# A change to a kernel

A Trainium2 kernel in raw Bass. Each change is traced through the code before it is run; then its result is given, and at the end why.

## The inputs

From the reference program:

~~~python
D_MODEL = 2048
BATCH = 1
SEQ = 256
DEPTH = 1
GRID_W = 64
MIX_WIDTH = D_MODEL
NA_WIDTH = D_MODEL // 4
NA_HEAD_DIM = 64
NA_HEADS = NA_WIDTH // NA_HEAD_DIM
NA_WIN_ROWS = 8
NA_WIN_COLS = 16
RW_WIDTH = 3 * D_MODEL // 8
RW_HEAD_DIM = 64
RW_HEADS = RW_WIDTH // RW_HEAD_DIM
DECAY_LORA = 64
ICLR_LORA = 64
GATE_LORA = 128
RET_WIDTH = MIX_WIDTH - NA_WIDTH - RW_WIDTH
RET_HEAD_DIM = 128
RET_HEADS = RET_WIDTH // RET_HEAD_DIM
RET_CHUNK = 128
NA_IN_COLS = 3 * NA_WIDTH
RW_IN_COLS = 3 * RW_WIDTH + 2 * DECAY_LORA + 2 * ICLR_LORA + GATE_LORA
RET_IN_COLS = 4 * RET_WIDTH
IN_COLS = NA_IN_COLS + RW_IN_COLS + RET_IN_COLS
D_FF = 4 * D_MODEL
NORM_EPS = 1e-6
LNX_EPS = 64e-5
kernel_name = 'hybrid_natten_rwkv7_retention_encoder'
_drawn_inputs = setup_inputs
def setup_inputs(seed: int = 0) -> dict:
    key = jax.random.key(seed)
    ks = jax.random.split(key, 24)
    f32 = jnp.float32
    def nrm(k, shape, scale):
        return jax.random.normal(k, shape, f32) * scale
    def gain(k, shape, base=1.0):
        return base + 0.05 * jax.random.normal(k, shape, f32)
    return {
        'x': nrm(ks[0], (BATCH, SEQ, D_MODEL), 1.0),
        'pre_mix_g': gain(ks[1], (DEPTH, D_MODEL)),
        'w_in': nrm(ks[2], (DEPTH, D_MODEL, IN_COLS), D_MODEL ** -0.5),
        'na_rpb': nrm(ks[3], (DEPTH, NA_HEADS, 2 * NA_WIN_ROWS - 1, 2 * NA_WIN_COLS - 1), 0.5),
        'rw_mu_prev': jax.random.uniform(ks[4], (DEPTH, RW_IN_COLS), f32, 0.0, 0.5),
        'rw_mu_next': jax.random.uniform(ks[5], (DEPTH, RW_IN_COLS), f32, 0.0, 0.5),
        'rw_w0': jax.random.uniform(ks[6], (DEPTH, 2, RW_WIDTH), f32, -4.0, 1.0),
        'rw_w2': nrm(ks[7], (DEPTH, 2, DECAY_LORA, RW_WIDTH), 0.5 * DECAY_LORA ** -0.5),
        'rw_a0': nrm(ks[8], (DEPTH, 2, RW_WIDTH), 0.5),
        'rw_a2': nrm(ks[9], (DEPTH, 2, ICLR_LORA, RW_WIDTH), 0.5 * ICLR_LORA ** -0.5),
        'rw_k_k': gain(ks[10], (DEPTH, RW_WIDTH), 0.85),
        'rw_k_a': gain(ks[11], (DEPTH, RW_WIDTH), 1.0),
        'rw_r_k': nrm(ks[12], (DEPTH, RW_HEADS, RW_HEAD_DIM), 0.1),
        'rw_g2': nrm(ks[13], (DEPTH, GATE_LORA, RW_WIDTH), GATE_LORA ** -0.5),
        'rw_lnx_g': gain(ks[14], (DEPTH, RW_WIDTH)),
        'rw_lnx_b': nrm(ks[15], (DEPTH, RW_WIDTH), 0.02),
        'w_out': nrm(ks[16], (DEPTH, MIX_WIDTH, D_MODEL), MIX_WIDTH ** -0.5),
        'post_mix_g': gain(ks[17], (DEPTH, D_MODEL)),
        'pre_mlp_g': gain(ks[18], (DEPTH, D_MODEL)),
        'w_up': nrm(ks[19], (DEPTH, D_MODEL, D_FF), D_MODEL ** -0.5),
        'w_down': nrm(ks[20], (DEPTH, D_FF, D_MODEL), D_FF ** -0.5),
        'post_mlp_g': gain(ks[21], (DEPTH, D_MODEL)),
    }
def setup_inputs(seed=0):
    import zlib
    import numpy as np
    out = dict(_drawn_inputs(seed))
    spreads = {}
    factors = {'rw_w2': 2.84, 'rw_k_k': 4.04, 'rw_lnx_b': 5.356}
    for name, (base, spread) in spreads.items():
        noise = np.random.default_rng([zlib.crc32(name.encode()), seed]).standard_normal(out[name].shape)
        drawn = base * np.exp(spread * noise) if base else spread * noise
        out[name] = __import__('jax').numpy.asarray(drawn.astype(out[name].dtype))
    for name, factor in factors.items():
        out[name] = (out[name] * factor).astype(out[name].dtype)
    return out
~~~

## The kernel

This version passes the check below. Parts that the changes do not touch are left out, as marked.

~~~python
from contextlib import ExitStack
import math
import numpy as np
import concourse.bass as bass
from concourse import mybir
ALU = mybir.AluOpType
ACT = mybir.ActivationFunctionType
F32 = mybir.dt.float32
F32R = mybir.dt.float32r
AX_X = mybir.AxisListType.X
P = 128
T = 256
# ... lines 13 to 25 left out
C = 64
NC = T // C
LEVELS = [2, 4, 8, 16, 32]
EPS, LNX_EPS = 1e-6, 64e-5
DECAY = math.exp(-0.5)
# ... lines 31 to 59 left out
KEY_GAPS = 4
TURN_GAPS, TAIL_GAPS = KEY_GAPS + 2 * len(LEVELS), 3 * NC
# ... lines 62 to 89 left out
    table, at = {}, 0
# ... lines 91 to 94 left out
CST, CST_N = offsets(("ident", P), ("ones", P), ("bm", 4 * P), ("off", (len(LEVELS) + 1) * C), ("eye", C), ("keep", T))
LATE, LATE_N = offsets(("flip", P), ("win", GRID_W), ("cos", T), ("sin", T))
def constants():
# ... lines 98 to 119 left out
    off = np.stack([(j // (2 * m) == t // (2 * m)) & (j // m != t // m) for m in [1] + LEVELS], 1)
# ... lines 121 to 138 left out
def layer(nc, x, pre_mix_g, w_in, na_rpb, rw_mu_prev, rw_mu_next, rw_w0, rw_w2, rw_a0, rw_a2, rw_k_k, rw_k_a,
          rw_r_k, rw_g2, rw_lnx_g, rw_lnx_b, w_out, post_mix_g, pre_mlp_g, w_up, w_down, post_mlp_g,
          cst_d, late_d, decay_d, out):
    with ExitStack() as ctx:
# ... lines 143 to 154 left out
        small = sb("small", [P, 256])
# ... lines 156 to 163 left out
        bank = [psum[:, b] for b in range(8)]
# ... lines 165 to 201 left out
        cs = cut(X2, T)
        ce = cut(X2 + 256, T)
        e_inc = cut(X2 + 512, T)
# ... lines 205 to 215 left out
        gs = cut(GS, 2, C)
        state = cut(GS + 128, 2, C)
# ... lines 218 to 223 left out
        ar, bms, az, bkt, uv, ec = [], [], [], [], [], []
        for q, at in enumerate((Q0, Q1)):
            ar.append(cut(at, 2, NC, 3 * C))
            bms.append(cut(at + 1536, 4 * NC, P))
# ... lines 228 to 230 left out
            ec.append(small[:, 16 + 8 * q:24 + 8 * q].rearrange("p (d c) -> p d c", d=2))
# ... lines 232 to 273 left out
        q_s = cut(W_ + 4352, T)
        sts = cut(BK, TT, T)
        junk = cut(BK + 512, TT, P)
        v_tok = cut(BK + 768, TT, P)
        y_f = cut(1536, RET_CT, T)
        silu_s = cut(0, RET_CT, T)
        o_all = cut(LATE_W, RET_CT, TT, P)
        y_na = cut(X2 + 1536, NA_T // 3, T)
        u = cut(0, FF_T, T)
        x1 = cut(16384, TT, D)
        gains = cut(20480, D)
        relu_t = cut(22528, 2, 512)
        o_sb = cut(0, TT, D)
        y_sb = cut(0, TT, D)
        square_out = cut(8192, 2, TT, 2, HALF)
        token_scale = cut(23552, T)
        eps = small[:, 240:241]
        s = {n: sem(n) for n in (
            "x_in", "x_in_next", "ident_in", "consts_in", "vec_in", "lora_in", "g2_in", "bias_in", "table_in", "decay_in", "gain_in", "x_again", "out_written",
            "eps_set", "ss_done", "sq_done", "rs_done", "xn_ready", "xt_done", "h_hi", "h_lo",
            "vec_t", "vec_ready", "coef_ready",
            "hi_half", "lo_half", "gemm_half", "bank_free", "pad_free", "zs_ready",
# ... lines 296 to 302 stand in the diff
            "pt_done", "pt_ready", "o_done", "p_scaled", "y_na_ready",
            "silu_sig", "silu_ready", "gate_drained", "rot_in", "qk_ready", "vt_done", "v_tok_ready", "st_done", "st_ready",
            "ro_done", "ro_ready", "ret_ms", "ret_root", "ret_rs", "on_ready", "ont_done", "yf_ready", "y_hi", "y_lo", "yss_done", "ypart_done", "yroot_done", "yrs_done", "x1_ready", "hss_done", "hpart_done", "hroot_done", "hrs_done", "scale_done", "scale_ready", "up_scaled", "half_copied", "held_free",
            "relu_free", "uhi_done", "ulo_done", "o_ready",
            "dve_step")}
        raw_in = [sem(f"raw_in{r}") for r in range(RAW)]
        block = ctx.enter_context(nc.Block())
        def link(eng, counter, name, ins):
            counter[0] += 1
            ins.then_inc(s[name], 1)
            eng.wait_ge(s[name], counter[0])
        def run(pieces):
            for piece in pieces:
                piece()
        def nothing():
            pass
        def stage_a(gap, feed, tilde, products, level, chunk, starts, closing=(), tail=()):
            def turn(t):
                p = t % 2
                steps = [step for n in range(NC) for step in chunk(t - 1, 1 - p, n)] if t else [nothing] * 3 * NC
                early, between, behind = [()] * KEY_GAPS, [()] * 5, [()] * 5
                if t < RW_CT - 1:
# ... lines 325 to 327 left out
                    between = [(tl[1],), (), (), (), (tl[4],)]
# ... lines 329 to 335 left out
                products(t, p, steps[:KEY_GAPS], early)
                for n in range(len(LEVELS)):
                    level(t, p, n, steps[KEY_GAPS + 2 * n:KEY_GAPS + 2 * n + 2], between[n], behind[n])
# ... lines 339 to 342 left out
            for n in range(DENSE_GAPS):
                gap()
                if n in starts:
                    run(named[starts[n]])
            for t in range(RW_CT):
                turn(t)
            for n in range(NC):
                g, u, state = chunk(RW_CT - 1, 1, n)
# ... lines 351 to 353 left out
                run(closing[2 + 2 * n:4 + 2 * n])
                gap()
                state()
                run(tail[n:n + 1])
# ... lines 358 to 379 left out
        def backwards(tile, at):
            tokens = tile[:, at:at + GRID_W]
            steps = [list(pair) for pair in tokens.ap]
            last, count = steps[-1]
            return bass.AP(tensor=tokens.tensor, offset=tokens.offset + last * (count - 1),
                           ap=steps[:-1] + [[-last, count]])
# ... lines 386 to 414 left out
        def new_columns(matrix, d, n):
            axes = " ".join("pn"[:len(matrix.shape) - 1])
            split = matrix.rearrange(f"{axes} (b s t) -> {axes} b s t", s=2, t=LEVELS[n])
            return split[:, :, d] if len(matrix.shape) == 2 else split[:, :, :, d]
        def packed(view, n):
            axes = " ".join("pn"[:len(view.shape) - 1])
            return view.rearrange(f"{axes} (b t) -> {axes} b t", t=LEVELS[n])
        def raw_landed(eng, h):
            eng.wait_ge(raw_in[h % RAW], 16 * (h // RAW + 1))
        def chunks(view):
            return view.rearrange("p (c t) -> p c t", t=C)
# ... lines 426 to 485 left out
        def _(pool):
# ... lines 487 to 491 left out
            def feed(t):
                return [nothing] * 4
            def tilde(t, p):
# ... lines 495 to 504 left out
                def bonus():
                    pool.wait_ge(s["kd_ready"], 2 * t + 2)
                    pool.wait_ge(s["vb_done"], t)
                    pool.tensor_tensor(tmp, kd[:, 0], kd[:, 1], ALU.add).then_inc(s["kd_summed"], 1)
                    pool.tensor_copy(vst, zv[:, t]).then_inc(s["v_copied"], 1)
                def queries(d):
# ... lines 511 to 514 left out
                    a_ = ar[p][:, d]
                    pool.tensor_tensor(a_[:, :, 0:C], chunks(kkn), chunks(e_exc), ALU.mult)
                    pool.tensor_tensor(a_[:, :, C:2 * C], chunks(zr[:, t]), chunks(e_inc), ALU.mult).then_inc(
# ... lines 518 to 521 left out
                return [first, nothing, bonus_and_queries, lambda: key_rate(1), nothing, lambda: queries(1), nothing]
            def products(t, p, steps, early):
# ... lines 524 to 527 left out
                def first_inverse(d):
                    pool.wait_ge(s["bm_ready"], 4 * t + (2 * d + 2))
                    half = slice(d * NC, (d + 1) * NC)
                    if d == 0:
                        pool.wait_ge(s["query_ready"], 2 * t + 2)
                        for e in range(2):
                            h = slice(e * C, e * C + C)
                            last = pool.tensor_tensor(p1s[h, half], bms[p][h, e * NC:(e + 1) * NC, h],
# ... lines 536 to 540 left out
                    pool.tensor_tensor(zt[:, half], p1s[:, half], eye.unsqueeze(1).broadcast_to([P, NC, C]),
                                       ALU.add).then_inc(s["zt_first"], 1)
# ... lines 543 to 548 left out
                steps[0]()
                run(early[0])
# ... lines 551 to 553 left out
                for n in range(1, KEY_GAPS):
                    steps[n]()
                    run(early[n])
            def level(t, p, n, steps, between, behind):
                run(steps)
                run(between)
                run(behind)
            def chunk(b, q, n):
                def decay_state():
                    pool.wait_ge(s["s_ready"], 3 * b + n)
                    for d in range(2):
                        c = n if d == 0 else NC - 1 - n
                        last = pool.tensor_scalar(state_dec[:, d], state[:, d], ec[q][:, d, c:c + 1], None, ALU.mult)
                    last.then_inc(s["dec_ready"], 1)
                return decay_state if n in (1, 2) else nothing, nothing, nothing
            stage_a(nothing, feed, tilde, products, level, chunk, STARTS)
# ... lines 570 to 572 left out
            for h in range(NA_HEADS):
                b_h = bias[:, h].rearrange("p t (r c) -> p (t r) c", c=GRID_W)
                pool.tensor_tensor(b_h, b_h, win, ALU.add).then_inc(s["bias_ready"], 1)
            pool.wait_ge(s["y_added"], 2 * RW_CT)
# ... lines 577 to 596 left out
        def _(dve):
# ... lines 598 to 614 left out
            nxt(dve.tensor_scalar(small[:, 64:64 + RW_T], vect("mup"), -1.0, 1.0, ALU.mult, ALU.add))
            dve.tensor_tensor(small[:, 64:64 + RW_T], small[:, 64:64 + RW_T], vect("mun"), ALU.subtract).then_inc(
                s["coef_ready"], 1)
            dve.tensor_scalar(small[:, 32:32 + RW_CT], vect("ka"), -1.0, 1.0, ALU.mult, ALU.add)
# ... lines 619 to 632 left out
            def shift(g):
                tiles = group_tiles(g)
                dve.wait_ge(s["bank_free"], g + 1)
                for mu, at in (("mup", 0), ("mun", 2)):
                    for j, n in enumerate(tiles):
                        ct = RW_ORDER[n]
                        z = z_of(ct)
                        last = dve.scalar_tensor_tensor(z, zpad[:, g % 2, j, at:at + T], vect(mu)[:, ct:ct + 1], z,
                                                        ALU.mult, ALU.add)
# ... lines 642 to 667 left out
            def feed(t):
# ... lines 669 to 672 left out
                    nxt(dve.tensor_scalar(kk_ss, kk_ss, 1e-12, None, ALU.max))
                    nxt(dve.reciprocal(kk_ss, kk_ss))
                    dve.scalar_tensor_tensor(kkn, zk[:, t], small[:, 48 + t:49 + t], kk_ss, ALU.mult,
                                             ALU.mult).then_inc(s["kk_ready"], 1)
                return [nothing] * 3 + [kk_norm]
            def tilde(t, p):
                r_i = zr[:, t]
                def sums(d):
                    s_i = sig_w[:, d]
                    if t == 0 and d == 0:
                        dve.wait_ge(s["consts_in"], 16)
                    dve.wait_ge(s["lora_free"], 4 * t + (3 - 2 * d))
                    dve.wait_ge(s["exp_ready"], 6 * t + 3 * d)
                    dve.tensor_tensor_scan(cs, keep, s_i, 0.0, ALU.mult, ALU.add).then_inc(s["cum_ready"], 1)
                    dve.wait_ge(s["cum_ready"], 5 * t + (2 * d + 1))
                    if d == 0:
                        dve.tensor_tensor(ce, cs, s_i, ALU.subtract).then_inc(s["cum_ready"], 1)
                    else:
                        dve.tensor_tensor(chunks(ce), chunks(cs)[:, :, C - 1:C].broadcast_to([P, NC, C]), chunks(cs),
                                          ALU.subtract).then_inc(s["cum_ready"], 1)
                        dve.wait_ge(s["cum_ready"], 5 * t + 4)
# ... lines 694 to 701 stand in the diff
                    dve.scalar_tensor_tensor(k_[:, :, 0:C], chunks(bn), -1.0, chunks(e_inv), ALU.mult, ALU.mult)
                    dve.tensor_tensor(k_[:, :, C:2 * C], chunks(kd[:, d]), chunks(e_inv), ALU.mult).then_inc(
                        s["tilde_ready"], 1)
                return [nothing, lambda: sums(0), nothing, lambda: keys(0), lambda: sums(1), nothing, lambda: keys(1)]
            def products(t, p, steps, early):
                r_i, v_i = zr[:, t], zv[:, t]
                def bonus():
                    dve.wait_ge(s["kd_summed"], t + 1)
                    dve.scalar_tensor_tensor(tmp, tmp, vect("rk")[:, t:t + 1], r_i, ALU.mult, ALU.mult).then_inc(
                        s["bonus_in"], 1)
                def mask_products(d):
                    dve.wait_ge(s["bm_done"], 2 * t + (d + 1))
                    for e in range(2):
                        dve.tensor_tensor(bms[p][:, (2 * d + e) * NC:(2 * d + e + 1) * NC],
                                          bank[4 + e].rearrange("p (c t) -> p c t", t=P),
                                          bm_mask[:, d, e].unsqueeze(1).broadcast_to([P, NC, P]),
                                          ALU.mult).then_inc(s["bm_ready"], 1)
                def first_inverse(d):
                    half = slice(d * NC, (d + 1) * NC)
                    if d:
                        dve.wait_ge(s["bm_ready"], 4 * t + 4)
                        for e in range(2):
                            h, o = slice(e * C, e * C + C), slice((1 - e) * C, (2 - e) * C)
                            last = dve.tensor_tensor(p1s[o, half], bms[p][h, (2 + e) * NC:(3 + e) * NC, h],
# ... lines 726 to 738 left out
                steps[0]()
                gap()
                run(early[0])
# ... lines 742 to 744 left out
                steps[1]()
                first_transposed(0)
                gap()
                run(early[1])
                take_bonus()
                first_transposed(1)
                steps[2]()
                gap()
                run(early[2])
                steps[3]()
                gap()
                run(early[3])
            def level(t, p, n, steps, between, behind):
                def take_p(d):
                    half, new = slice(d * NC, (d + 1) * NC), slice(d * C // 2, (d + 1) * C // 2)
                    dve.wait_ge(s["p1_done"], 10 * t + (2 * n + d + 1))
                    p_ps = bank[4 + d][:, 0:T // 2].rearrange("p (n t) -> p n t", t=C // 2)
                    if n < len(LEVELS) - 1:
                        wide = [P, NC, C // 2 // LEVELS[n], LEVELS[n]]
                        dve.tensor_tensor(packed(p1s[:, half, new], n), packed(p_ps, n),
                                          new_columns(off[:, n + 1], d, n).unsqueeze(1).broadcast_to(wide),
                                          ALU.mult).then_inc(s["p1_ready"], 1)
                        return
                    dve.scalar_tensor_tensor(p1s[:, half, new], p_ps, off[:, n + 1, d * C // 2:d * C // 2 + 1],
                                             eye[:, new].unsqueeze(1).broadcast_to([P, NC, C // 2]), ALU.mult,
                                             ALU.add).then_inc(s["p1_ready"], 1)
                def take_q(d):
                    if n == len(LEVELS) - 1:
                        return
                    half = slice(d * NC, (d + 1) * NC)
                    dve.wait_ge(s["q_done"], 10 * t + (2 * n + d + 1))
# ... lines 776 to 781 stand in the diff
                    else:
                        transposed(zt, zd, d, "zt_ready")
                take_p(0)
                take_p(1)
                run(steps[:1])
                gap()
                run(between)
# ... lines 789 to 802 stand in the diff
                        s["u_high"], 1)
                def new_state():
                    if n == NC - 1:
                        return
                    dve.wait_ge(s["s_done"], 3 * b + (n + 1))
                    if n:
                        dve.wait_ge(s["dec_ready"], 2 * b + n)
                    for d in range(2):
                        c = n if d == 0 else NC - 1 - n
                        new = bank[3][:, d * C:(d + 1) * C]
                        if n == 0:
                            last = dve.tensor_scalar(state[:, d], new, ec[q][:, d, c:c + 1], None, ALU.mult)
                        else:
                            last = dve.scalar_tensor_tensor(state[:, d], new, ec[q][:, d, c:c + 1], state_dec[:, d],
                                                            ALU.mult, ALU.add)
                    last.then_inc(s["s_ready"], 1)
                def add_y():
                    if n < 2:
                        return
                    dve.wait_ge(s["y_done"], 4 * b + (n + 1))
# ... lines 823 to 834 stand in the diff
                mean, rstd = small[:, 96:96 + N][:, cols], small[:, 128:128 + N][:, cols]
                sq = ysq[:, cols]
                wide = [P, (tiles.stop - tiles.start) * NC, C]
                def sums():
                    dve.wait_ge(s["y_added"], 2 * tiles.stop)
                    nxt(dve.tensor_reduce(mean, y, AX_X, ALU.add))
                def centre():
                    nxt(dve.tensor_scalar(mean, mean, -1.0 / C, None, ALU.mult))
                    nxt(dve.tensor_tensor(y, y, mean.unsqueeze(2).broadcast_to(wide), ALU.add))
                def squares():
                    dve.wait_ge(s["bkt_done"], RW_CT)
                    nxt(dve.tensor_tensor(sq, y, y, ALU.mult))
                def variance():
                    nxt(dve.tensor_reduce(rstd, sq, AX_X, ALU.add))
                def mean_square():
                    dve.tensor_scalar(rstd, rstd, 1.0 / C, LNX_EPS, ALU.mult, ALU.add).then_inc(s["ln_ms"], 1)
                def scale():
                    dve.wait_ge(s["ln_root"], count)
                    nxt(dve.reciprocal(rstd, rstd))
                    dve.tensor_tensor(y, y, rstd.unsqueeze(2).broadcast_to(wide), ALU.mult).then_inc(s["ln_ready"], 1)
                return [sums, centre, squares, variance, mean_square, scale]
            N = RW_CT * NC
            stage_a(gap, feed, tilde, products, level, chunk, STARTS, closing=norm_steps(slice(0, RW_CT - 1), 1))
            gap()
            def take_turned(t):
                dve.wait_ge(s["yt_done"], t // 2 + 1)
                dve.tensor_scalar(y_rw[:, t], yt_bank[t // 2][:, (t % 2) * T:(t % 2 + 1) * T], vect("lg")[:, t:t + 1],
                                  vect("lb")[:, t:t + 1], ALU.mult, ALU.add).then_inc(s["yt_taken"], 1)
# ... lines 863 to 869 left out
            dve.wait_ge(s["y_added"], 2 * RW_CT)
            scale_q(0)
            run(norm_steps(slice(RW_CT - 1, RW_CT), 2))
# ... lines 873 to 878 left out
            def maxima(i):
# ... lines 880 to 882 left out
                dve.tensor_tensor(sx.rearrange("p e t k -> p e (t k)"), psum[:, 2:4],
                                  bias[:, 2 * i:2 * i + 2].rearrange("p e t k -> p e (t k)"), ALU.add).then_inc(
# ... lines 885 to 891 left out
            def summed_recurrence():
                dve.wait_ge(s["yt_taken"], RW_CT)
                dve.tensor_tensor(y_rw, y_rw, zr, ALU.add).then_inc(s["y_rw_sum"], 1)
# ... lines 895 to 898 left out
            def rotate(i):
# ... lines 900 to 908 left out
                dve.tensor_tensor(qk, qk, qk_cos, ALU.add).then_inc(s["qk_ready"], 1)
# ... lines 910 to 928 left out
            def mean_of_heads(first, end):
                ss = small[:, 176 + TT * first:176 + TT * end]
                dve.wait_ge(s["ro_ready"], 3 * end)
                dve.tensor_scalar(ss, ss, 1.0 / P, EPS, ALU.mult, ALU.add).then_inc(s["ret_ms"], 1)
# ... lines 933 to 1002 left out
            def gained(stage, t, between=nothing):
# ... lines 1004 to 1007 left out
                between()
# ... lines 1009 to 1014 left out
            def add_half(dst, t, j, rs, name):
                cols = slice(j * HALF, (j + 1) * HALF)
                dve.scalar_tensor_tensor(dst[:, t, cols], y_sb[:, t, cols], rs, x1[:, t, cols], ALU.mult,
                                         ALU.add).then_inc(s[name], 1)
# ... lines 1019 to 1042 left out
            def sum_halves(q):
# ... lines 1044 to 1046 left out
                dve.tensor_tensor(r, halves[:, :, 1], r, ALU.add).then_inc(s["bank_free"], 1)
# ... lines 1048 to 1069 left out
        def _(act):
# ... lines 1071 to 1078 left out
            for t in range(TT):
# ... lines 1080 to 1082 left out
                act.activation(small[:, 4 + t:5 + t], small[:, t:t + 1], ACT.Sqrt, bias=eps, scale=1.0 / D).then_inc(
                    s["sq_done"], 1)
            act.wait_ge(s["vec_ready"], 1)
            def split_h(gain, blocks=range(KT)):
                for k in blocks:
                    act.wait_ge(s["xt_done"], gain[1] + k + 1)
                    act.activation(act_hi[:, k], bank[2 + k % 6][:, 0:T], ACT.Copy,
                                   scale=vect(gain[0])[:, k:k + 1]).then_inc(s["h_hi"], 1)
            def hi(h):
                raw_landed(act, h)
                slot_free(act, h)
                act.activation(by_half(h, high(h)), by_pair(h, raw[:, h % RAW]), ACT.Copy).then_inc(s["hi_half"], 1)
# ... lines 1095 to 1098 left out
            def to_zs(g):
# ... lines 1100 to 1103 left out
                act.activation(zpad[:, g % 2, 0:len(tiles), 1:T + 1], ps.rearrange("p (a t) -> p a t", t=T), ACT.Copy)
                for j, n in enumerate(tiles):
                    ct = RW_ORDER[n]
                    last = act.activation(z_of(ct), ps[:, j * T:(j + 1) * T], ACT.Copy, scale=small[:, 64 + ct:65 + ct])
                last.then_inc(s["bank_free"], 1)
            def to_nr(g):
# ... lines 1110 to 1123 left out
                act.activation(cut(nr_at(j), 2 * T), bank[6 + g % 2], ACT.Copy).then_inc(s["bank_free"], 1)
# ... lines 1125 to 1141 left out
            def feed(t):
                def square():
                    act.wait_ge(s["pad_free"], 3 + GROUP_OF[K_(t)])
                    act.wait_ge(s["kk_summed"], t)
                    act.activation(kk_sq, zk[:, t], ACT.Square, scale=vect("kk")[:, t:t + 1]).then_inc(s["kk_sqd"], 1)
# ... lines 1147 to 1153 left out
                def lora():
                    act.wait_ge(s["cum_ready"], 5 * t)
                    act.wait_ge(s["kb_ready"], 2 * t)
                    act.wait_ge(s["lora_done"], t + 1)
                    for d in (1, 0):
                        for n, (dst, bias_name) in enumerate(((sig_w, "w0"), (rate, "a0"))):
                            act.activation(dst[:, d], bank[LORA_BANK[d]][:, n * T:(n + 1) * T], ACT.Sigmoid,
                                           bias=vect(bias_name)[:, d * RW_CT + t:d * RW_CT + t + 1]).then_inc(
                                s["lora_free"], 1)
                    if t == RW_CT - 1:
                        act.wait_ge(s["pad_free"], 2 + RW_GROUPS)
                        act.activation(z_gd, z_gd, ACT.Sigmoid)
                return [square, root, lora, nothing]
            def tilde(t, p):
                def key_scales():
                    act.wait_ge(s["kd_summed"], t)
                    act.wait_ge(s["tilde_ready"], 2 * t)
                    act.wait_ge(s["lora_free"], 4 * t + 4)
                    for e in range(2):
                        act.activation(kd[:, e], rate[:, e], ACT.Identity, bias=small[:, 32 + t:33 + t],
                                       scale=vect("ka")[:, t:t + 1]).then_inc(s["kd_scaled"], 1)
                def decays(d):
                    act.wait_ge(s["cum_ready"], 5 * t + (3 * d + 2))
                    act.wait_ge(s["query_ready"], 2 * t + d)
                    if d == 1:
                        act.wait_ge(s["tilde_ready"], 2 * t + 1)
                    act.activation(e_inc, cs, ACT.Exp, scale=-DECAY).then_inc(s["exp_ready"], 1)
                    act.activation(e_exc, ce, ACT.Exp, scale=-DECAY).then_inc(s["exp_ready"], 1)
                    act.activation(e_inv, cs, ACT.Exp, scale=DECAY).then_inc(s["exp_ready"], 1)
                def again(d):
                    act.wait_ge(s["tilde_ready"], 2 * t + (d + 1))
                    act.wait_ge(s["query_ready"], 2 * t + (d + 1))
                    for v in (ar[p][:, d], bk[:, d]):
                        last = act.activation(v[C:P, :, 2 * C:3 * C], v[C:P, :, 0:C], ACT.Copy)
                    last.then_inc(s["again_ready"], 1)
                return [key_scales, lambda: decays(0), nothing, lambda: again(0), lambda: decays(1), nothing,
                        lambda: again(1)]
            def products(t, p, steps, early):
                steps[0]()
                gap()
                run(early[0])
                steps[1]()
                gap()
                run(early[1])
                act.wait_ge(s["vb_done"], t + 1)
                uv_d = uv[p].rearrange("p (d c) e v -> p d c e v", d=2)
                v_ps = bank[2][:, 0:T].rearrange("p (c v) -> p c v", v=C)
                for d in range(2):
                    act.activation(uv_d[C:P, d, :, 0, :], v_ps[C:P], ACT.Copy)
                    last = act.activation(uv_d[0:C, d, :, 1, :], v_ps[0:C], ACT.Copy)
                last.then_inc(s["v_taken"], 1)
                act.wait_ge(s["bkt_done"], t + 1)
                for e in range(2):
                    act.activation(bkt[p][:, e], bank[4 + e].rearrange("p (n k) -> p n k", k=C), ACT.Copy).then_inc(
                        s["bkt_ready"], 1)
                steps[2]()
                gap()
                run(early[2])
                steps[3]()
                gap()
                run(early[3])
            def level(t, p, n, steps, between, behind):
                def take_inverse(d):
                    act.wait_ge(s["q_done"], 10 * t + (2 * n + d + 1))
                    act.activation(az[p][:, d * NC:(d + 1) * NC],
                                   bank[4 + d][:, T:2 * T].rearrange("p (n t) -> p n t", t=C),
# ... lines 1220 to 1238 stand in the diff
                                   ACT.Copy).then_inc(s["u_low"], 1)
                def y():
                    if n >= 2:
                        return
# ... lines 1243 to 1250 stand in the diff
                act.wait_ge(s["ln_ms"], count)
                part = rstd[:, tiles.start * NC:tiles.stop * NC]
                act.activation(part, part, ACT.Sqrt).then_inc(s["ln_root"], 1)
            def take_gate(n):
                act.wait_ge(s["gate_done"], n + 1)
                act.activation(gate[:, 2 * n:2 * n + 2].rearrange("p a t -> p (a t)"), gate_bank[n], ACT.Copy).then_inc(
                    s["gate_ready"], 1)
            stage_a(gap, feed, tilde, products, level, chunk, STARTS,
                    closing=[nothing] * 5 + [lambda: root(slice(0, RW_CT - 1), 1)],
                    tail=[lambda n=n: take_gate(n) for n in range(3)])
            for t in range(TT):
                act.wait_ge(s["vna_done"], t + 1)
                act.wait_ge(s["y_added"], 2 * RW_CT)
                act.activation(v_na[:, t], bank[t], ACT.Copy).then_inc(s["vna_ready"], 1)
            gap()
            root(slice(RW_CT - 1, RW_CT), 2)
            gap()
            def gate_heads(first, end):
                part = first // 4
                ss = small[:, 176 + TT * first:176 + TT * end]
                drained(act, NA_T + 3 * RET_CT + end - 1)
# ... lines 1272 to 1276 left out
            def head_of(n):
# ... lines 1278 to 1289 left out
                act.activation(act_hi[:, k], src, ACT.Copy).then_inc(s["y_hi"], 1)
            def weights(i):
                act.wait_ge(s["mx_ready"], i + 1)
                for e in range(2):
                    for t in range(TT):
                        n = 2 * e + t
                        act.activation(sx[:, e, t], sx[:, e, t], ACT.Exp, bias=small[:, 160 + n:161 + n],
                                       accum_out=small[:, 164 + n:165 + n]).then_inc(s["p_ready"], 1)
            def turn(i):
# ... lines 1299 to 1301 left out
                act.activation(v_tok, bank[5][:, 0:T].rearrange("p (t v) -> p t v", t=TT), ACT.Copy).then_inc(
# ... lines 1303 to 1306 left out
                if attend:
# ... lines 1308 to 1312 left out
                    for h in range(T // GRID_W):
                        last = act.activation(y_na[:, i, h * GRID_W:(h + 1) * GRID_W], backwards(bank[1], h * GRID_W),
                                              ACT.Copy)
# ... lines 1316 to 1324 left out
                act.activation(o_all[:, i].rearrange("p t v -> p (t v)"), bank[5][:, T:2 * T],
                               ACT.Copy).then_inc(s["ro_ready"], 1)
# ... lines 1327 to 1343 left out
            def half_squares(j, src, out, base, rs, count, sums_done, part_done, root_done):
# ... lines 1345 to 1347 left out
                if j == 0:
                    act.activation(rs, total, ACT.Identity, bias=eps, scale=1.0 / D).then_inc(s[part_done], 1)
                else:
                    act.wait_ge(s[part_done], count + 1)
                    act.activation(rs, total, ACT.Sqrt, bias=rs, scale=1.0 / D).then_inc(s[root_done], 1)
# ... lines 1353 to 1373 left out
            for k in range(KT):
# ... lines 1375 to 1377 left out
                act.activation(act_hi[:, k], norm_place(k), ACT.Copy, scale=vect("g2")[:, k:k + 1]).then_inc(s["h_hi"], 1)
# ... lines 1379 to 1384 left out
            act.activation(token_scale, bank[7][:, 0:T], ACT.Copy).then_inc(s["scale_ready"], 1)
            def copy_halves(q):
# ... lines 1387 to 1389 left out
                act.activation(relu_t[:, q % 2].rearrange("p (n t) -> p n t", n=2), halves[:, :, 0], ACT.Copy).then_inc(
# ... lines 1391 to 1395 left out
            def u_split(m):
                act.wait_ge(s["relu_free"], 3 + m // 2)
                act.wait_ge(s["gemm_half"], DOWN_H - 1 if m < U_RING else DOWN_H + 2 * (m - U_RING) + 2)
                act.activation(u_hi[:, m % U_RING], u[:, m], ACT.Copy).then_inc(s["uhi_done"], 1)
# ... lines 1400 to 1411 left out
        def _(pe):
# ... lines 1413 to 1462 left out
            def feed(t):
# ... lines 1464 to 1482 left out
                return [nothing, kk_sum, lora, nothing]
            def tilde(t, p):
                return [nothing] * 7
            def products(t, p, steps, early):
                def key_products(d):
                    pe.wait_ge(s["tilde_ready"], 2 * t + (d + 1))
                    pe.wait_ge(s["query_ready"], 2 * t + (d + 1))
                    pe.wait_ge(s["again_ready"], 2 * t + (d + 1))
                    for c in range(NC):
                        for e in range(2):
                            h = slice(e * C, e * C + C)
                            last = pe.matmul(bank[4 + e][:, c * P:(c + 1) * P], bk[h, d, c, e * C:e * C + P],
                                             ar[p][h, d, c, e * C:e * C + P], start=True, stop=True)
# ... lines 1496 to 1508 left out
                pe.wait_ge(s["z_ready"], 2 * t)
                key_products(0)
                steps[0]()
                gap()
                run(early[0])
                pe.wait_ge(s["bm_ready"], 4 * t + 2)
                key_products(1)
                steps[1]()
                gap()
                run(early[1])
# ... lines 1519 to 1527 left out
                steps[2]()
                gap()
                run(early[2])
                steps[3]()
                gap()
                run(early[3])
# ... lines 1534 to 1536 left out
            def level(t, p, n, steps, between, behind):
                final = n == len(LEVELS) - 1
# ... lines 1539 to 1544 left out
                def make_p():
                    pe.wait_ge(s["zd_ready"], 10 * t + (2 * n + 2))
                    for m, d, e, h, to in tiles():
                        dst = packed(bank[4 + d][to, m * C // 2:(m + 1) * C // 2], n)
                        src = new_columns(zd[h, d * NC + m], d, n)
                        last = pe.matmul(dst, bms[p][h, (2 * d + e) * NC + m, h], src, start=True, stop=True)
                        if m == NC - 1 and e == 1:
                            last.then_inc(s["p1_done"], 1)
                def make_q():
                    if n == 0:
                        pe.wait_ge(s["zt_first"], 2 * t + 2)
                    else:
                        pe.wait_ge(s["zt_ready"], 8 * t + 2 * n)
                    pe.wait_ge(s["p1_ready"], 10 * t + (2 * n + 2))
                    if final:
                        pe.wait_ge(s["unit_set"], 2 * t + 2)
                    for m, d, e, h, at in tiles():
                        if not final:
                            last = pe.matmul(bank[4 + d][h, T + m * C // 2:T + (m + 1) * C // 2], zt[at, d * NC + m],
                                             p1s[at, d * NC + m, d * C // 2:(d + 1) * C // 2], start=True, stop=True)
                        else:
                            last = pe.matmul(bank[4 + d][h, T + m * C:T + (m + 1) * C], p1s[at, d * NC + m],
                                             zt[at, d * NC + m], start=True, stop=True)
                        if m == NC - 1 and e == 1:
                            last.then_inc(s["q_done"], 1)
                make_p()
                run(steps[:1])
                gap()
                run(between)
                make_q()
                run(steps[1:])
# ... lines 1576 to 1582 stand in the diff
                    slot = (0, 1) if m < 2 else (1, 0)
                    for d in range(2):
# ... lines 1585 to 1591 stand in the diff
                def g():
                    if n in (0, 3):
                        pe.wait_ge(s["y_added"], 2 * b + n // 3)
                    else:
                        pe.wait_ge(s["y_copied"], 2 * b + n)
                    if n == 0:
                        pe.wait_ge(s["z_ready"], 2 * b + 2)
                    if n == 0:
                        pe.wait_ge(s["v_taken"], b + 1)
                        last = v_part(0)
                    if n:
                        pe.wait_ge(s["s_ready"], 3 * b + n)
                        pe.wait_ge(s["v_part"], 3 * b + n)
# ... lines 1605 to 1616 stand in the diff
                            last = pe.matmul(bank[3][h, d * C:(d + 1) * C], az[q][h, d * NC + cd[d]], gs[h, at[d]],
                                             start=True, stop=True)
                    last.then_inc(s["u_done"], 1)
                    if n:
# ... lines 1621 to 1627 stand in the diff
                def state_and_y():
                    pe.wait_ge(s["u_low"], 4 * b + (n + 1))
                    pe.wait_ge(s["u_high"], 4 * b + (n + 1))
                    if n < NC - 1:
                        for d in range(2):
                            for e in range(2):
                                last = pe.matmul(bank[3][e * C:(e + 1) * C, d * C:(d + 1) * C],
                                                 bkt[q][:, e, d * NC + cd[d]], uv[q][:, d * NC + cd[d], e],
                                                 start=True, stop=True)
                        last.then_inc(s["s_done"], 1)
# ... lines 1638 to 1644 stand in the diff
                return g, u, state_and_y
            def gate_products(n):
                pe.wait_ge(s["g2_in"], 16)
                for t in range(2 * n, 2 * n + 2):
                    last = pe.matmul(gate_bank[n][:, (t % 2) * T:(t % 2 + 1) * T], g2s[:, t * P:(t + 1) * P], z_gd,
                                     start=True, stop=True)
                last.then_inc(s["gate_done"], 1)
            def turn_y(tiles):
                for t in tiles:
                    for c in range(NC):
                        for e in range(2):
                            h, o = slice(e * C, e * C + C), slice((1 - e) * C, (2 - e) * C)
                            at = (t % 2) * T + c * C
                            last = pe.matmul(yt_bank[t // 2][h, at:at + C], zk[o, t, c * C:(c + 1) * C], ident[o, o],
                                             start=True, stop=True)
                    if t % 2:
                        last.then_inc(s["yt_done"], 1)
            def turn_first():
                pe.wait_ge(s["gate_ready"], 2)
                pe.wait_ge(s["ln_ready"], 1)
                turn_y(range(0, RW_CT - 2))
# ... lines 1666 to 1668 left out
            pe.wait_ge(s["y_added"], 2 * RW_CT)
# ... lines 1670 to 1854 left out
~~~

## The check

Each version is built for the chip and then run in the instruction-level simulator with its race detector on. The run must end, and the outputs must be finite and agree with the reference within bounds. A version can fail by a data race, a semaphore race, a deadlock, NaN or inf, wrong values, a read of memory that it has not written, or a refusal by the build. The simulator fills memory that was never written with NaN and refuses most reads of bytes that still belong to an earlier tile. The race detector takes semaphore waits and drains, with what follows from them, as order. Queue order serves between TensorE's matmuls and transposes, except in the row-tile case below; on another engine it does not order a compute instruction's write after an earlier compute instruction's read, whatever the distance. It also counts as data races, when nothing orders them, two engines on one PSUM bank and 32-partition quadrant, reads included; two matmuls from different row tiles of one tiling mode into one bank and quadrant; and two Pool instructions in which different Q7 cores both read or both write the same 16 partitions, the cores being counted from each operand's start partition. A wait on an engine's compute instruction covers its earlier compute instructions. Most reads of SBUF or PSUM bytes last written under another tensor's name are refused, padding included.

## Change 1, to the kernel above

~~~diff
--- before.py
+++ after.py
@@ -296,7 +296,7 @@
             "lora_done", "lora_free", "wd_ready", "quarter_done", "kk_sqd", "kk_summed", "kk_root", "kk_ready",
             "cum_ready", "exp_ready", "kb_ready", "bonus_in", "kd_scaled", "kd_ready", "kd_summed", "v_copied", "tilde_ready", "again_ready", "bm_done",
             "bkt_done", "vb_done", "bm_ready", "bkt_ready", "v_taken", "bonus_out", "query_ready", "zd_ready", "zt_ready", "zt_first", "unit_set", "p0_low", "p0_high",
-            "p1_done", "v_part", "p1_ready", "q_done", "z_ready", "gy_done", "g_low", "g_high", "u_done", "u_low", "u_high",
+            "p1_done", "v_part", "p1_ready", "q_done", "z_ready", "gy_done", "g_ready", "u_done", "u_low", "u_high",
             "s_done", "s_ready", "dec_ready", "y_done", "y_copied", "y_added",
             "ln_ms", "ln_root", "ln_ready", "gate_done", "gate_ready", "yt_done", "yt_taken", "y_rw_sum", "y_rw_ready",
             "bias_ready", "vna_done", "vna_ready", "q_ready", "sc_done", "biased", "mx_ready", "p_ready", "rinv_ready",
@@ -694,8 +694,6 @@
                         dve.tensor_tensor(cs, ce, s_i, ALU.add).then_inc(s["cum_ready"], 1)
                 def keys(d):
                     dve.wait_ge(s["exp_ready"], 6 * t + (3 * d + 3))
-                    last_t = C - 1 if d == 0 else 0
-                    dve.tensor_copy(ec[p][:, d], chunks(e_inc)[:, :, last_t])
                     dve.wait_ge(s["kd_ready"], 2 * t + (d + 1))
                     dve.wait_ge(s["kb_ready"], 2 * t + (d + 1))
                     k_ = bk[:, d]
@@ -776,6 +774,9 @@
                     q_ps = bank[4 + d][:, T:T + T // 2].rearrange("p (n t) -> p n t", t=C // 2)
                     z_new = new_columns(zd[:, half], d, n)
                     dve.tensor_tensor(z_new, packed(q_ps, n), z_new, ALU.add).then_inc(s["zd_ready"], 1)
+                def turn_q(d):
+                    if n == len(LEVELS) - 1:
+                        return
                     dve.wait_ge(s["zd_ready"], 10 * t + (2 * (n + 1) + d + 1))
                     if d:
                         crossed(zt, zd, "zt_ready")
@@ -789,14 +790,13 @@
                 take_q(0)
                 take_q(1)
                 run(steps[1:])
+                turn_q(0)
+                turn_q(1)
                 gap()
                 run(behind)
             def chunk(b, q, n):
-                gy = [bank[e][:, 0:2 * C].rearrange("p (d v) -> p d v", d=2) for e in range(2)]
+                g_ps, y_ps = (bank[e][:, 0:2 * C].rearrange("p (d v) -> p d v", d=2) for e in range(2))
                 both = slice(n, 2 * NC - n, 2 * NC - 1 - 2 * n)
-                def g():
-                    dve.wait_ge(s["gy_done"], 4 * b + (n + 1))
-                    dve.tensor_copy(gs[C:P], gy[1][C:P]).then_inc(s["g_high"], 1)
                 def u():
                     dve.wait_ge(s["u_done"], 4 * b + (n + 1))
                     dve.tensor_copy(uv[q][C:P, both, 1], bank[3][C:P, 0:2 * C].rearrange("p (d v) -> p d v", d=2)).then_inc(
@@ -823,12 +823,11 @@
                     dve.wait_ge(s["y_copied"], 2 * b + 2)
                     y_i = chunks(zk[:, b])
                     order = slice(NC - 1 - n, n + 1, 2 * n - NC + 1)
-                    dve.tensor_tensor(y_i[0:C, order], gy[1][0:C], y_i[0:C, order], ALU.add)
-                    dve.tensor_tensor(y_i[C:P, order], gy[0][C:P], y_i[C:P, order], ALU.add).then_inc(s["y_added"], 1)
+                    dve.tensor_tensor(y_i[:, order], y_ps, y_i[:, order], ALU.add).then_inc(s["y_added"], 1)
                 def state_and_y():
                     new_state()
                     add_y()
-                return g, u, state_and_y
+                return nothing, u, state_and_y
             def norm_steps(tiles, count):
                 cols = slice(tiles.start * NC, tiles.stop * NC)
                 y = zk.rearrange("p i (c v) -> p (i c) v", v=C)[:, cols]
@@ -1179,6 +1178,8 @@
                         act.wait_ge(s["tilde_ready"], 2 * t + 1)
                     act.activation(e_inc, cs, ACT.Exp, scale=-DECAY).then_inc(s["exp_ready"], 1)
                     act.activation(e_exc, ce, ACT.Exp, scale=-DECAY).then_inc(s["exp_ready"], 1)
+                    last_t = C - 1 if d == 0 else 0
+                    act.activation(ec[p][:, d], chunks(cs)[:, :, last_t], ACT.Exp, scale=-DECAY)
                     act.activation(e_inv, cs, ACT.Exp, scale=DECAY).then_inc(s["exp_ready"], 1)
                 def again(d):
                     act.wait_ge(s["tilde_ready"], 2 * t + (d + 1))
@@ -1220,19 +1221,22 @@
                                    ACT.Copy).then_inc(s["z_ready"], 1)
                 run(steps[:1])
                 gap()
-                run(between)
                 if n == len(LEVELS) - 1:
                     take_inverse(0)
                     take_inverse(1)
-                run(steps[1:])
+                    run(steps[1:])
+                    run(between)
+                else:
+                    run(between)
+                    run(steps[1:])
                 gap()
                 run(behind)
             def chunk(b, q, n):
-                gy = [bank[e][:, 0:2 * C].rearrange("p (d v) -> p d v", d=2) for e in range(2)]
+                g_ps, y_ps = (bank[e][:, 0:2 * C].rearrange("p (d v) -> p d v", d=2) for e in range(2))
                 both = slice(n, 2 * NC - n, 2 * NC - 1 - 2 * n)
                 def g():
                     act.wait_ge(s["gy_done"], 4 * b + (n + 1))
-                    act.activation(gs[0:C], gy[0][0:C], ACT.Copy).then_inc(s["g_low"], 1)
+                    act.activation(gs, g_ps, ACT.Copy).then_inc(s["g_ready"], 1)
                 def u():
                     act.wait_ge(s["u_done"], 4 * b + (n + 1))
                     act.activation(uv[q][0:C, both, 0], bank[3][0:C, 0:2 * C].rearrange("p (d v) -> p d v", d=2),
@@ -1243,8 +1247,7 @@
                     act.wait_ge(s["y_done"], 4 * b + (n + 1))
                     y_i = chunks(zk[:, b])
                     order = slice(n, NC - n, NC - 1 - 2 * n)
-                    act.activation(y_i[0:C, order], gy[1][0:C], ACT.Copy)
-                    act.activation(y_i[C:P, order], gy[0][C:P], ACT.Copy).then_inc(s["y_copied"], 1)
+                    act.activation(y_i[:, order], y_ps, ACT.Copy).then_inc(s["y_copied"], 1)
                 return g, u, y
             rstd = small[:, 128:128 + RW_CT * NC]
             def root(tiles, count):
@@ -1576,7 +1579,7 @@
                 gap()
                 run(behind)
             def chunk(b, q, n):
-                gy = [bank[e][:, 0:2 * C].rearrange("p (d v) -> p d v", d=2) for e in range(2)]
+                g_ps, y_ps = (bank[e][:, 0:2 * C].rearrange("p (d v) -> p d v", d=2) for e in range(2))
                 cd = (n, NC - 1 - n)
                 at = (0, 1) if n < 2 else (1, 0)
                 def v_part(m):
@@ -1585,7 +1588,7 @@
                         c = (m, NC - 1 - m)[d]
                         for e in range(2):
                             h, o = slice(e * C, e * C + C), slice((1 - e) * C, (2 - e) * C)
-                            last = pe.matmul(gy[e][h, slot[d]], bms[q][o, (2 * d + e) * NC + c, h],
+                            last = pe.matmul(g_ps[h, slot[d]], bms[q][o, (2 * d + e) * NC + c, h],
                                              uv[q][o, d * NC + c, e], start=d == 0, stop=m == 0,
                                              skip_group_check=True)
                     return last
@@ -1605,12 +1608,11 @@
                         for d in range(2):
                             for e in range(2):
                                 h = slice(e * C, e * C + C)
-                                last = pe.matmul(gy[e][h, at[d]], ar[q][h, d, cd[d], 2 * e * C:2 * e * C + C], state[h, d],
+                                last = pe.matmul(g_ps[h, at[d]], ar[q][h, d, cd[d], 2 * e * C:2 * e * C + C], state[h, d],
                                                  start=False, stop=True, skip_group_check=True)
                     last.then_inc(s["gy_done"], 1)
                 def u():
-                    pe.wait_ge(s["g_low"], 4 * b + (n + 1))
-                    pe.wait_ge(s["g_high"], 4 * b + (n + 1))
+                    pe.wait_ge(s["g_ready"], 4 * b + (n + 1))
                     for d in range(2):
                         for e in range(2):
                             h = slice(e * C, e * C + C)
@@ -1621,7 +1623,7 @@
                         for d in range(2):
                             for e in range(2):
                                 h, o = slice(e * C, e * C + C), slice((1 - e) * C, (2 - e) * C)
-                                pe.matmul(gy[e][o, at[d]], ar[q][h, d, cd[d], C:2 * C], state[h, d], start=d == 0,
+                                pe.matmul(y_ps[o, at[d]], ar[q][h, d, cd[d], C:2 * C], state[h, d], start=d == 0,
                                           stop=False, skip_group_check=True)
                     if n < NC - 1:
                         v_part(n + 1).then_inc(s["v_part"], 1)
@@ -1638,7 +1640,7 @@
                     for d in range(2):
                         for e in range(2):
                             o = slice((1 - e) * C, (2 - e) * C)
-                            last = pe.matmul(gy[e][o, at[d]], bms[q][:, (2 * d + e) * NC + cd[d], o],
+                            last = pe.matmul(y_ps[o, at[d]], bms[q][:, (2 * d + e) * NC + cd[d], o],
                                              uv[q][:, d * NC + cd[d], e], start=n == 0 and d == 0, stop=True,
                                              skip_group_check=True)
                     last.then_inc(s["y_done"], 1)
~~~

### Trace

1. Hunks, in order.
 - Names: `g_low` and `g_high` become one semaphore, `g_ready`.
 - DVE `keys(d)`: the copy of the chunk-end columns of `e_inc` into `ec[p][:, d]` is removed.
 - DVE `level`: the turning of `zd` into `zt` moves from `take_q` to `turn_q`, after `run(steps[1:])`.
 - DVE `chunk`: `g` is removed, and `add_y` is one instruction on `y_ps` (bank 1).
 - ACT `decays(d)`: a new Exp of `cs` at the chunk ends goes into `ec[p][:, d]`, ahead of `e_inv`.
 - ACT `level`: at n = 4, `between` runs after the inverses. ACT `g` copies all of `g_ps` (bank 0) into `gs`, and ACT `y` is one copy from bank 1.
 - PE: `v_part` and the G products go to `g_ps` (bank 0), the Y products to `y_ps` (bank 1), and `u` waits on `g_ready`.

2. The G and Y banks. `v_part` writes `g_ps[h, slot[d]]` from rows `o`, and the state part writes `g_ps[h, at[d]]` from rows `h`. For e = 0 both land on partitions 0-63, from opposite row tiles. Do they collide? `v_part(n + 1).then_inc(s["v_part"], 1)` is waited for by `pe.wait_ge(s["v_part"], 3 * b + n)` before the state products when n > 0. At n = 0 the state products lie past omitted lines, but the printed `last = v_part(0)` reaches `gy_done` directly. This closes for n > 0.

3. Accumulation flags. In `v_part`, d = 0 starts for each e. e = 0 touches quadrants 0-1 and e = 1 touches 2-3, so each clear precedes the d = 1 product of its own quadrants. The Trainium skill's PSUM page gives the zero region as bank × written quadrants, so merging e = 0 and e = 1 into one bank clears nothing of the other half. The same holds for Y: `start=d == 0` on `y_ps[o, ...]`. G and Y no longer share a bank, so neither clears the other.

4. Reuse of `y_ps`. PE `g` for n = 1, 2 waits for `y_copied >= 2b + n`. For n = 3 it waits for `y_added >= 2b + 1`, and for the next b at n = 0 for `y_added >= 2b`. Each chunk now gives one `y_copied` (n < 2) or one `y_added` (n >= 2), as before. The Y products of chunk n come after that wait, so bank 1 is free. `v_part(n + 1)` writes bank 0 after `g_ready >= 4b + n + 1`, when ACT has finished reading it. Partitions also agree: the old `gy[1][0:C]` and `gy[0][C:P]` were exactly the two halves now in `y_ps`. Closed.

5. `gs`. ACT writes all 128 partitions after `gy_done >= 4b + n + 1`. The PE products that read the old `gs` precede that increment in the PE queue, and a wait covers earlier instructions. Closed.

6. `turn_q`. Its wait, `zd_ready >= 10t + 2(n + 1) + d + 1`, is on DVE's own increments, issued in `take_q`. DVE chunk steps now come before the turn. PE's matching chunk step follows `make_q(n)`, and `zt_ready` is first needed by `make_q(n + 1)`, which is later. No cycle appears. At n = 4 `turn_q` returns, as `take_q` does.

7. ACT at n = 4: `take_inverse` waits for `q_done`, whose inputs do not depend on `decays(1)` of the next tile. Its `z_ready` comes sooner than before. Closed.

8. `ec`, the producer side. The new Exp reads `cs` after `cum_ready >= 5t + 3d + 2`. For d = 1, DVE rewrote `cs` with its fifth increment of the tile, which that wait covers. The value equals the selected column of `e_inc`. The following `e_inv` carries `exp_ready`, and DVE `keys(d)` waits for `6t + 3d + 3`, so the first later reader sees the write. Read-after-write closes. A 4-element output with a strided input is legal for ACT in SBUF.

9. `ec`, the reader side of the previous tile. In turn t the chunk steps are `chunk(t - 1, 1 - p, n)`, which read `ec[1 - p]`. The tilde work placed under `if t < RW_CT - 1` is for t + 1, whose parity is also 1 - p. The line that builds `tl` is left out, but with two buffers, and tile t's in use by `products(t, p, ...)`, only that parity fits. Does anything keep the new write behind the old reads?

10. Run turn t = 1: b = 0, q = 0, next tile 2 with p = 0. There are 12 chunk steps, step 3n + k for chunk n. `products` takes 0-3, level 0 takes 4-5, level 1 takes 6-7, level 2 takes 8-9 and level 3 takes 10-11. The printed `between = [(tl[1],), (), (), (), (tl[4],)]` puts `sums(0)` (DVE) and `decays(0)` (ACT) in level 0.
 - ACT queue at level 0: step 4 (`u`, n = 1), gap, `decays(0)` of tile 2, step 5 (`y`, n = 1).
 - DVE queue at level 0: step 4, gap, `sums(0)`, `take_q`, then step 5, `new_state` for n = 1.
 - `new_state` reads `ec[q][:, d, c:c + 1]`: for n = 1, d = 0 that is column 1 of `ec[0][:, 0]`, and for n = 2 it is column 2, at step 8.

11. What `decays(0)` of tile 2 waits for: `cum_ready >= 12`, given by DVE `sums(0)`, and `query_ready >= 4`, given by tile 1's queries, already needed by `key_products` of turn 1. Neither follows `new_state` n = 1, which DVE issues after `sums(0)`. In the other direction, `new_state` waits for `s_done >= 2`, which PE reaches through `u_low >= 2` and `u_high >= 2`. ACT's `u_low` increment is step 4, ahead of `decays(0)`. `dec_ready >= 1` comes from Pool and brings no ACT order past that point. So the ACT write of `ec[0][:, 0]` and the DVE read of its column 1 are unordered.

12. Pool too: `decay_state` for n = 1 reads `ec[q][:, 0, 1:2]` after `s_ready >= 1`. Its only printed signal is `dec_ready`, which DVE waits for after `sums(0)`. Nothing printed puts that read before ACT's write either.

13. For n = 2 the write is even ordered first: ACT `g` at step 6 follows `decays(0)`, its `g_ready` leads through PE to `s_done`, and `new_state` n = 2 then reads tile 2's decay in place of tile 0's. That gives wrong values as well.

14. Could the removed copy have had the same trouble? It sat in `keys(0)` = `tl[3]`, not in `between`, and on DVE itself. Its exact placement is left out. The same tilde tail rewrites `ar[1 - p]`, still read by chunk 3's products at steps 9-10, so it must stand late. `decays(0)` was safe early because it wrote only `e_inc`, `e_exc` and `e_inv`, which the chunk steps do not read.

15. Weighing: the banks, flags and semaphore counts close. The early `ec` write on ACT does not. The race with `new_state` and `decay_state` at n = 1 of turn 1 is met before the stale-free but wrong decay at n = 2 can reach an output comparison. The forecast is a data race on `ec`, with wrong values behind it.

Verdict before the run: it fails with a data race (chance of passing: 4 in 100).

### Result

The version failed with a data race.

~~~text
RaceCondition: Single-core race (core 0)
WRITE(small) without proper synchronization with prior op READ(small) which is Pool instruction #40, but this WRITE is only synchronized with Pool instructions through #37.
Prior Instruction I-971 :  PL TensorScalarPtr wait:S[s_ready]>=1 out=[dt.float32@arena_set+20480:[[24704, 128], [1, 64]]] in=[dt.float32@arena_set+20352:[[24704, 128], [1, 64]], dt.float32@small_set+17:[[256, 128], [1, 1]]] op0=AluOpType.mult reverse0=False op1=AluOpType.bypass reverse1=False apply_transpose=False is_tensor_scalar_addr=False is_scalar_tensor_tensor=False is_tensor_tensor_scan=False negate_second_output=False 
Current Instruction I-4477 : ACT Activation out=[dt.float32@small_set+16:[[256, 128], [1, 4]]] in=[dt.float32@arena_set+14655:[[24704, 128], [64, 4]], 0, -0.6065306597126334, 0] func=ActivationFunctionType.Exp 
~~~

## Trying a fix

Step 12 found it: Pool #40, I-971, waiting for `s_ready` at 1, reads `small` column 17, inside columns 16-19 that ACT's I-4477 writes, ordered only behind Pool #37. The write must move behind the old tile's last `new_state`; `again(d)` supplies that through `tilde_ready`.

~~~diff
--- before.py
+++ after.py
@@ -1175,14 +1175,15 @@
                     act.wait_ge(s["cum_ready"], 5 * t + (3 * d + 2))
                     act.wait_ge(s["query_ready"], 2 * t + d)
+                    act.wait_ge(s["again_ready"], 2 * t + d)
                     if d == 1:
                         act.wait_ge(s["tilde_ready"], 2 * t + 1)
                     act.activation(e_inc, cs, ACT.Exp, scale=-DECAY).then_inc(s["exp_ready"], 1)
                     act.activation(e_exc, ce, ACT.Exp, scale=-DECAY).then_inc(s["exp_ready"], 1)
-                    last_t = C - 1 if d == 0 else 0
-                    act.activation(ec[p][:, d], chunks(cs)[:, :, last_t], ACT.Exp, scale=-DECAY)
                     act.activation(e_inv, cs, ACT.Exp, scale=DECAY).then_inc(s["exp_ready"], 1)
                 def again(d):
                     act.wait_ge(s["tilde_ready"], 2 * t + (d + 1))
                     act.wait_ge(s["query_ready"], 2 * t + (d + 1))
+                    last_t = C - 1 if d == 0 else 0
+                    act.activation(ec[p][:, d], chunks(e_inc)[:, :, last_t], ACT.Copy)
                     for v in (ar[p][:, d], bk[:, d]):
                         last = act.activation(v[C:P, :, 2 * C:3 * C], v[C:P, :, 0:C], ACT.Copy)
~~~

`tilde_ready` comes from `keys(d)`, where the passing kernel wrote `ec`, so it follows the old reads, Pool's through `dec_ready`. New readers follow `again_ready` through PE and `s_done`. Copying from `e_inc` avoids a `cs` already being rewritten; the self-wait in `decays` keeps `e_inc` until it is copied. The risk is a deadlock if the left-out placement puts `decays(1)` ahead of `again(0)`, which is unlikely, or a second fault that the race hid. Chance of passing: 84 in 100.

The patched version passed the check.

The run confirms that moving the write into `again(d)` removes the race and that the added self-wait does not deadlock; the patched version was not run on a chip. It cures the fault, with the value still made on ACT, and gives up the early slot and the separate Exp. That `keys(0)` follows the last old `new_state` was inferred from the passing kernel, since its placement is left out. The `e_inc` wait was not tested alone.

## Why change 1 failed

The rule, from the check: a write must be ordered after another engine's earlier read by semaphore waits or drains, with what follows from them. Before the change the DVE copy in `keys(d)` was likely queued behind `new_state` for n = 2, whose `dec_ready` wait covers the Pool reads; its placement is left out.

A chip would be harmed (not run): the code orders the early write before `new_state` for n = 2, which then uses tile 2's decay.

The trace in hindsight. Steps 10 to 12 decided it. Step 2 is false in "the state products lie past omitted lines": they are printed in the kernel under `if n:`, directly after the `v_part` wait, so at n = 0 there are none and the doubt closes. Step 9 inferred the next tile's parity from the two buffers, since the `tl` line is left out; the message's offsets bear it out. Step 14 inferred the old copy's late place, which stays unprinted; the patched version's pass agrees with it. Step 13's wrong decay at n = 2 follows from the code, though no run shows it.

To carry over. When the write of a double-buffered value moves to another engine or an earlier pipeline slot, list every reader of that buffer's previous tile on all engines, and check that waits or drains, with what follows from them, order each engine's last such read before the new write.
